# A change to a kernel

A Trainium2 kernel in Tile. Each change is traced through the code before it is run; then its result is given, and at the end why.

## The inputs

From the reference program:

~~~python
D_MODEL = 1024
BATCH = 1
SEQ = 512
DEPTH = 1
DEC_BATCH = 8
DEC_SEQ = 4
PAST_LEN = 256
PAGE_SIZE = 128
D_CONV = 512
CONV_WIDTH = 3
N_HEADS = 8
HEAD_DIM = 64
D_ATTN = N_HEADS * HEAD_DIM
Q_BLOCK = 128
N_GROUPS = 4
EXPERTS_PER_GROUP = 4
N_EXPERTS = N_GROUPS * EXPERTS_PER_GROUP
TOP_K = 2
D_EXPERT = 512
LN_EPS = 1e-5
DEEPNORM_ALPHA = (2 * DEPTH) ** 0.25
DEEPNORM_BETA = (8 * DEPTH) ** -0.25
N_IN = 3 * D_CONV + 3 * D_ATTN + N_HEADS + 2 * D_MODEL
SPLIT_POINTS = (D_CONV, 2 * D_CONV, 3 * D_CONV,
                3 * D_CONV + D_ATTN, 3 * D_CONV + 2 * D_ATTN, 3 * D_CONV + 3 * D_ATTN,
                3 * D_CONV + 3 * D_ATTN + N_HEADS, 3 * D_CONV + 3 * D_ATTN + N_HEADS + D_MODEL)
kernel_name = 'hybrid_conv_fox_hmoe_decode_step'
_drawn_inputs = setup_inputs
def setup_inputs(seed: int = 0) -> dict:
    key = jax.random.key(seed)
    ks = jax.random.split(key, 24)
    n_pages = PAST_LEN // PAGE_SIZE
    n_used = DEC_BATCH * n_pages
    n_pool = n_used + (n_used + 3) // 4
    f32 = jnp.float32
    nrm = lambda k, shape, s: jax.random.normal(k, shape, f32) * s
    page_table = jax.random.permutation(ks[0], n_pool)[:n_used].reshape(DEC_BATCH, n_pages).astype(jnp.int32)
    return {
        'x_prompt': nrm(ks[1], (BATCH, SEQ, D_MODEL), 1.0),
        'x_sample': nrm(ks[2], (DEC_BATCH, DEC_SEQ, D_MODEL), 1.0),
        'cache_k': nrm(ks[3], (DEPTH, n_pool, PAGE_SIZE, N_HEADS, HEAD_DIM), 1.0),
        'cache_v': nrm(ks[4], (DEPTH, n_pool, PAGE_SIZE, N_HEADS, HEAD_DIM), 1.0),
        'cache_logf': jax.nn.log_sigmoid(3.0 + nrm(ks[5], (DEPTH, n_pool, PAGE_SIZE, N_HEADS), 1.0)),
        'state_conv': nrm(ks[6], (DEPTH, DEC_BATCH, CONV_WIDTH - 1, D_CONV), 0.5),
        'page_table': page_table,
        'w_in': nrm(ks[7], (DEPTH, D_MODEL, N_IN), D_MODEL ** -0.5),
        'b_f': 3.0 + nrm(ks[8], (DEPTH, N_HEADS), 0.5),
        'conv_w': nrm(ks[9], (DEPTH, CONV_WIDTH, D_CONV), 0.5),
        'w_conv_out': nrm(ks[10], (DEPTH, D_CONV, D_MODEL), D_CONV ** -0.5),
        'w_attn_out': nrm(ks[11], (DEPTH, D_ATTN, D_MODEL), D_ATTN ** -0.5),
        'w_o': nrm(ks[12], (DEPTH, D_MODEL, D_MODEL), DEEPNORM_BETA * D_MODEL ** -0.5),
        'ln1_g': 1.0 + nrm(ks[13], (DEPTH, D_MODEL), 0.05),
        'ln1_b': nrm(ks[14], (DEPTH, D_MODEL), 0.02),
        'w_group': nrm(ks[15], (DEPTH, D_MODEL, N_GROUPS), D_MODEL ** -0.5),
        'w_router': nrm(ks[16], (DEPTH, D_MODEL, N_EXPERTS), D_MODEL ** -0.5),
        'w1': nrm(ks[17], (DEPTH, N_EXPERTS, D_MODEL, D_EXPERT), D_MODEL ** -0.5),
        'w3': nrm(ks[18], (DEPTH, N_EXPERTS, D_MODEL, D_EXPERT), D_MODEL ** -0.5),
        'w2': nrm(ks[19], (DEPTH, N_EXPERTS, D_EXPERT, D_MODEL), DEEPNORM_BETA * D_EXPERT ** -0.5),
        'ln2_g': 1.0 + nrm(ks[20], (DEPTH, D_MODEL), 0.05),
        'ln2_b': nrm(ks[21], (DEPTH, D_MODEL), 0.02),
    }
def setup_inputs(seed=0):
    import zlib
    import numpy as np
    out = dict(_drawn_inputs(seed))
    spreads = {}
    factors = {'cache_logf': 4.753, 'ln2_b': 2.755}
    for name, (base, spread) in spreads.items():
        noise = np.random.default_rng([zlib.crc32(name.encode()), seed]).standard_normal(out[name].shape)
        drawn = base * np.exp(spread * noise) if base else spread * noise
        out[name] = __import__('jax').numpy.asarray(drawn.astype(out[name].dtype))
    for name, factor in factors.items():
        out[name] = (out[name] * factor).astype(out[name].dtype)
    return out
~~~

## The kernel

This version passes the check below. Parts that the changes do not touch are left out, as marked.

~~~python
from contextlib import ExitStack
import concourse.bass as bass
import concourse.tile as tile
from concourse import mybir
from concourse._compat import with_exitstack
from concourse.masks import make_identity
import concourse._compat as _compat
def _quiet(msg, *args, **kwargs):
    kwargs.pop("level", None)
_compat.warn_once_per_call_stack = _quiet
_compat.log.warn_once_per_call_stack = _quiet
F32 = mybir.dt.float32
F32R = mybir.dt.float32r
BF = mybir.dt.bfloat16
I32 = mybir.dt.int32
AF = mybir.ActivationFunctionType
ALU = mybir.AluOpType
AX = mybir.AxisListType.X
PSUM = bass.MemoryType.PSUM
D = 1024
NPR = 512
NSM = 32
T = NPR + NSM
HT = T // 2
NT = 5
NH = 8
HD = 64
PG = 128
NE = 16
NG = 4
EG = 4
NR = NG + NE
DE = 512
EPS = 1e-5
ALPHA = 2.0 ** 0.25
CAP = 128
BIG = 1.0e30
FAR = 8192.0
NRB = 7
AHEAD = 5
THR0 = 16
YB = 3
NXG = 3
VW = 260
LATE = tuple(range(NRB + 6, NRB + 11))
C_XC, C_BG, C_CG, C_Q, C_K, C_V, C_FG, C_GA, C_GB = 0, 512, 1024, 1536, 2048, 2560, 3072, 3080, 4104
@with_exitstack
def layer_kernel(ctx: ExitStack, tc: tile.TileContext, i_, o_):
    nc = tc.nc
    mm = nc.tensor.matmul
    x_p = i_["x_prompt"].rearrange("a s d -> (a s) d")
    x_s = i_["x_sample"].rearrange("a s d -> (a s) d")
# ... lines 53 to 77 left out
    cs_o = o_[9].rearrange("l a r c -> (l a r) c")
    def rows_of(t):
        return 128 if t < 4 else NSM
    x1d = tc.dram_tile([T, D], F32, name="x1d")
    acc = tc.dram_tile([T, D], F32, name="acc")
    cdr = tc.dram_tile([NH, NPR], F32, name="cdr")
    const = ctx.enter_context(tc.tile_pool(name="const", bufs=1))
    base_p = ctx.enter_context(tc.tile_pool(name="basep", bufs=1))
    psum = ctx.enter_context(tc.tile_pool(name="psum", bufs=1, space=PSUM))
    ph1 = ExitStack()
    p1 = ph1.enter_context(tc.tile_pool(name="p1", bufs=1))
    def big(name, shape, dt=F32):
        return base_p.tile(shape, dt, name=name, tag="big", bufs=3)
    def ps_mm(name):
        return psum.tile([128, 2, 512], F32, name=name, tag="mm", bufs=2)
    def ps_s(name):
        return psum.tile([128, 512], F32, name=name, tag="s", bufs=2)
    def ps_t(name):
        return psum.tile([128, 4, 128], F32, name=name, tag="t", bufs=1)
    def ps_o(name):
        return psum.tile([128, 4, 128], F32, name=name, tag="o", bufs=1)
    def split(src, shape, name, eng=None):
        h = base_p.tile(shape, F32R, name=name + "h", tag="wh", bufs=4)
        l = base_p.tile(shape, F32R, name=name + "l", tag="wl", bufs=4)
        nc.scalar.activation(h, src, AF.Copy)
        (eng or nc.vector).tensor_sub(l, src, h.bitcast(F32))
        return h, l
    def mm3(out, ah, al, bh, bl, first, last):
        mm(out, al, bh, start=first, stop=False)
        mm(out, ah, bl, start=False, stop=False)
        mm(out, ah, bh, start=False, stop=last)
    ident = const.tile([128, 128], F32, name="ident")
    make_identity(nc, ident)
    def f8(name, dt=F32, shape=None):
        return p1.tile(shape or [128, 4, T], dt, name=name, tag="f8", bufs=5)
    def raw_tile(name, w=256):
        return base_p.tile([128, 8, w], F32, name=name, tag="raw", bufs=2)
    def raw_in(c0, name, w=256):
        r = raw_tile(name, w)
        nc.sync.dma_start(r, w_in[:, :, c0:c0 + w])
        return r
    xa = [f8(f"xa{a}", shape=[128, 2, D]) for a in range(3)]
    def x_in(t):
        n = rows_of(t)
        nc.sync.dma_start(xa[t // 2][:n, t % 2], x_p[t * 128:(t + 1) * 128, :] if t < 4 else x_s)
    x_in(0)
    rv = [raw_tile("wv0", VW)]
# ... lines 125 to 130 left out
    bfb = p1.tile([128, NH], F32, name="bfb")
    nc.gpsimd.dma_start(bfb, i_["b_f"].to_broadcast([128, NH]))
    cw = p1.tile([128, 3, 4], F32, name="cw")
    nc.gpsimd.dma_start(cw, i_["conv_w"].rearrange("l j (f p) -> p (l j) f", p=128),
                        allow_slow_non_contiguous=True)
    st_sb = p1.tile([16, 512], F32, name="st_sb", tag="stsb")
    nc.gpsimd.dma_start(st_sb, st_rows)
    ptb = p1.tile([128, 16], I32, name="ptb")
    nc.gpsimd.dma_start(ptb, ptab.rearrange("n j -> (n j)").unsqueeze(0).to_broadcast([128, 16]))
    pt16 = p1.tile([16, 1], I32, name="pt16")
    for j in range(2):
        nc.gpsimd.dma_start(pt16[8 * j:8 * j + 8, :], ptab[:, j:j + 1])
    wrr = const.tile([128, 8, NR], F32, name="wrr")
    nc.gpsimd.dma_start(wrr[:, :, :NG], w_g)
    nc.gpsimd.dma_start(wrr[:, :, NG:], w_r)
    gb = const.tile([128, 2, 8], F32, name="gb")
# ... lines 147 to 151 left out
    def x_feat(t):
        n = rows_of(t)
        cs = slice(t * 128, t * 128 + n)
        pm = ps_mm("xT").rearrange("p a (k c) -> p (a k) c", k=4)
        for k in range(8):
            nc.tensor.transpose(pm[:, k, :n], xa[t // 2][:n, t % 2, k * 128:(k + 1) * 128], ident[:n, :n])
        nc.scalar.activation(xth[:, :, cs], pm[:, :, :n], AF.Copy)
        nc.vector.tensor_sub(xtl[:, :, cs], pm[:, :, :n], xth[:, :, cs].bitcast(F32))
        if t == NT - 1:
            nc.vector.tensor_copy(smp, pm[:, :, :n])
    smp = const.tile([128, 8, NSM], F32, name="smp")
    sel = const.tile([128, NSM], F32, name="sel")
    halves = [(0, slice(0, HT)), (1, slice(HT, T))]
    def sample_rows(name, w_of, n, part):
        pm = ps_mm(name)
        for i in range(2):
            for c in range(4):
                k = 2 * c + i
                mm(pm[32 * c:32 * c + 32, 0, :n], smp[:, k], w_of(k), start=i == 0, stop=i == 1,
                   skip_group_check=True)
        nc.scalar.activation(part[:, :n], pm[:, 0, :n], AF.Copy)
        mm(pm[:NSM, 1, :n], sel, part[:, :n], start=True, stop=True)
        return pm[:NSM, 1, :n]
    v = p1.tile([128, NT, 512], F32, name="v")
    zf = p1.tile([128, NT, NH], F32, name="zf")
# ... lines 177 to 179 left out
    for un in range(2):
        hl = [split(rv[un][:, a:min(a + 3, 8)], [128, min(3, 8 - a), VW], "wv") for a in (0, 3, 6)]
        def w_of(k):
            return hl[k // 3][0][:, k % 3], hl[k // 3][1][:, k % 3]
        for t in (range(NT) if un == 0 else (4, 0, 1, 2, 3)):
            n = rows_of(t)
            if un == 0 and t + 1 < NT:
                x_feat(t + 1)
            if t < 4:
                pm = ps_mm("pv")
                ts = slice(t * 128, t * 128 + n)
                for k in range(8):
                    mm3(pm[:n, 0, :VW], xth[:, k, ts], xtl[:, k, ts], *w_of(k), k == 0, k == 7)
                pv = pm[:n, 0, :VW]
            else:
                part = p1.tile([128, VW], F32, name="vpart", tag="at_t", bufs=2)
                pv = sample_rows("pvs", lambda k: rv[un][:, k], VW, part)
            if un == 0:
                nc.scalar.activation(v[:n, t, :VW], pv, AF.Copy)
            else:
                nc.scalar.activation(v[:n, t, VW:], pv[:, :512 - VW], AF.Copy)
                nc.vector.tensor_add(zf[:n, t], pv[:, 512 - VW:], bfb[:n])
    nc.gpsimd.dma_start(vp_o.rearrange("(t p) c -> p t c", p=128), v[:, :4])
    nc.gpsimd.dma_start(vs_o, v[:NSM, 4])
    zz = zf.rearrange("p t h -> p (t h)")
    lft = p1.tile([128, NT, NH], F32, name="lft")
    def fs(name):
        return p1.tile([128, NT * NH], F32, name=name)
    az, ez, u, lu = fs("az"), fs("ez"), fs("uz"), fs("lu")
    nc.scalar.activation(az, zz, AF.Abs)
    nc.scalar.activation(ez, az, AF.Exp, scale=-1.0)
# ... lines 211 to 220 left out
    identb = const.tile([128, 128], BF, name="identb")
    nc.vector.tensor_copy(identb, ident)
    ones = p1.tile([128, 288], F32, name="ones")
    nc.gpsimd.memset(ones, 1.0)
    upto = p1.tile([128, 128], F32, name="upto")
    nc.gpsimd.affine_select(upto, ones[:, :128], pattern=[[1, 128]], compare_op=ALU.is_ge, fill=0.0,
                            base=0, channel_multiplier=-1)
    upto4 = p1.tile([NSM, NSM], F32, name="upto4")
# ... lines 229 to 231 left out
    cmask = p1.tile([128, 128], BF, name="cmask")
# ... lines 233 to 235 left out
    later = p1.tile([128, 128], F32, name="later")
    nc.gpsimd.affine_select(later, ones[:, :128], pattern=[[-1, 128]], compare_op=ALU.is_gt, fill=0.0,
                            base=0, channel_multiplier=1)
    before = const.tile([128, 128], BF, name="before")
    nc.gpsimd.affine_select(before, ones[:, :128], pattern=[[1, 128]], compare_op=ALU.is_gt, fill=0.0,
                            base=0, channel_multiplier=-1)
    onesb = const.tile([128, 128], BF, name="onesb")
    nc.gpsimd.memset(onesb, 1.0)
    rsel = p1.tile([NH, 4, NH, 4], F32, name="rsel")
# ... lines 245 to 247 left out
    prow = const.tile([128, 1], I32, name="prow")
    nc.gpsimd.iota(prow, pattern=[[0, 1]], base=0, channel_multiplier=1)
    pcol = const.tile([128, 1], F32, name="pcol")
    nc.vector.tensor_copy(pcol, prow)
    slot = const.tile([128, 128], BF, name="slot")
    nc.gpsimd.iota(slot, pattern=[[1, 128]], base=1, channel_multiplier=0,
                   allow_small_or_imprecise_dtypes=True)
    if CAP < 128:
        nc.vector.memset(slot[:, CAP:], -5.0)
    rn = p1.tile([128, 2], F32, name="rn")
    rni = p1.tile([128, 2], I32, name="rni")
# ... lines 259 to 261 left out
    coln = p1.tile([128, 2, 8, 4], F32, name="coln", tag="trc", bufs=2)
# ... lines 263 to 266 left out
    smask = p1.tile([128, 2, 32], BF, name="smask")
    for g in range(2):
        a = p1.tile([128, 32], F32, name="sma", tag="tra", bufs=2)
        b = p1.tile([128, 32], F32, name="smb", tag="trb", bufs=2)
# ... lines 271 to 276 left out
    pgi = p1.tile([128, 16], I32, name="pgi")
    nc.vector.tensor_scalar(pgi, ptb, float(PG), pcol, op0=ALU.mult, op1=ALU.add)
    pages = big("pages", [128, 8, 512])
    def page(rows, x, slot_):
        nc.gpsimd.indirect_dma_start(out=pages[:, slot_], out_offset=None, in_=rows,
                                     in_offset=bass.IndirectOffsetOnAxis(ap=pgi[:, x:x + 1], axis=0))
    for x in range(8):
        page(ck_rows, x, x)
    def proj_steps(wh, wl, box, name="pj"):
        pm = ps_mm(name)
        for hf, cs in halves:
            for k in range(8):
                mm3(pm[:, hf, :HT], wh[:, k], wl[:, k], xth[:, k, cs], xtl[:, k, cs], k == 0, k == 7)
                if k == 3:
                    yield
            if hf == 0:
                yield
        box.append(pm[:, :, :HT])
    def proj(wh, wl):
        box = []
        for _ in proj_steps(wh, wl, box):
            pass
        return box[0]
    def h2(ap):
        return ap.rearrange("p (a b) -> p a b", a=2)
    def cols(raw, c, name):
        return split(raw[:, :, c * 128:(c + 1) * 128], [128, 8, 128], name)
    qT, kT = f8("qT"), f8("kT")
    def qk_steps(un):
        raws = [raw_in(c0 + 256 * un, "wqk") for c0 in (C_Q, C_K)]
        for c in range(2):
            for dst, raw, sc in ((qT, raws[0], HD ** -0.5), (kT, raws[1], 1.0)):
                box = []
                yield from proj_steps(*cols(raw, c, "wqk"), box)
                nc.scalar.activation(h2(dst[:, 2 * un + c]), box[0], AF.Copy, scale=sc)
                yield
    stT = p1.tile([128, 4, 16], F32, name="stT")
    ych, ycl = f8("ych", F32R), f8("ycl", F32R)
    ctl = p1.tile([128, 4, 2 + 16], F32, name="ctl")
    def conv_steps():
        for un in range(2):
# ... lines 318 to 321 left out
            for c in range(2):
# ... lines 323 to 325 left out
                cg = p1.tile([128, T], F32, name="cg", tag="tra", bufs=2)
# ... lines 327 to 331 left out
                U = p1.tile([128, 2 + NPR + 48], F32, name="U", tag="trb", bufs=2)
# ... lines 333 to 339 left out
                V = p1.tile([128, T], F32, name="V", tag="trc", bufs=2)
# ... lines 341 to 353 left out
            for c in range(2):
# ... lines 355 to 357 left out
                V = vs[c]
# ... lines 359 to 362 left out
    def run(gen, n=10 ** 9):
        for _ in range(n):
            if next(gen, run) is run:
                return
# ... lines 367 to 375 left out
    cq = p1.tile([128, 4, NH], F32, name="cq")
    nc.vector.tensor_copy(cq.rearrange("p t h -> p (t h)"), cpv[:, :32])
    esb = p1.tile([NH, NSM], F32, name="esb")
# ... lines 379 to 382 left out
    nege = p1.tile([NH, NSM], F32, name="nege")
# ... lines 384 to 392 left out
    cc = p1.tile([NH, NPR], F32, name="cc", tag="stsb")
# ... lines 394 to 396 left out
    def later_steps():
        yield from qk_steps(1)
        yield from conv_steps()
    rest = later_steps()
    OT = f8("OT")
    ckbs = {}
    def scores(pr, i):
        if i == 0:
            ckbs[pr] = p1.tile([128, 2, NPR], F32, name="ckb", tag="ckb", bufs=2)
# ... lines 406 to 408 left out
        nm = p1.tile([128, 3, 2], F32, name="nm", tag="nm", bufs=4)
        out = []
        for hh in range(2):
            rs = slice(64 * hh, 64 * hh + 64)
            S = ps_s("S")
# ... lines 414 to 419 left out
            tt = p1.tile([128, 512], F32, name="at_t", tag="at_t", bufs=2)
# ... lines 421 to 423 left out
            pp = p1.tile([128, 512], F32, name="at_p", tag="at_p", bufs=4)
# ... lines 425 to 428 left out
        for hh in range(2):
            nc.vector.tensor_scalar(out[hh][:, :n], out[hh][:, :n], nm[:, 2, hh:hh + 1], None, op0=ALU.mult)
        return out
    def weights_t(i, pp):
        ptp = ps_mm("ptp")
        for hh in range(2):
            for j in range(i + 1):
                nc.tensor.transpose(ptp[:, hh, j * 128:(j + 1) * 128], pp[hh][:, j * 128:(j + 1) * 128], ident)
        pt = p1.tile([128, 2, 512], F32, name="at_pt", tag="at_pt", bufs=2)
        n = 128 * (i + 1)
        nc.scalar.activation(pt[:, :, :n], ptp[:, :, :n], AF.Copy)
        return pt
    def values(pr, i, pt):
        po = (ps_t if i % 2 else ps_o)("po")[:, 0]
        for j in range(i + 1):
            for hh in range(2):
                h = 2 * pr + hh
                mm(po[64 * hh:64 * hh + 64], v[:, j, h * HD:(h + 1) * HD], pt[:, hh, j * 128:(j + 1) * 128],
                   start=j == 0, stop=j == i, skip_group_check=True)
        nc.scalar.activation(OT[:, pr, i * 128:(i + 1) * 128], po, AF.Copy)
    jobs = [(pr, i) for pr in range(4) for i in range(4)]
    pp = scores(*jobs[0])
    for x, (pr, i) in enumerate(jobs):
        if x == 13:
            lg = p1.tile([16, PG, NH], F32, name="lg", tag="ckb", bufs=2)
# ... lines 454 to 465 left out
    lt = p1.tile([128, 16, NH], F32, name="lt", tag="lt")
# ... lines 467 to 473 left out
    dd = p1.tile([128, 2, 64], F32, name="dd", tag="dd")
    nc.vector.tensor_copy(dd, dps[:, 0].rearrange("p (a b) -> p a b", a=2))
    for g in range(2):
        tg = NPR + 16 * g
        qbd = p1.tile([128, 4, 4, 32], F32, name="qbd", tag="at_t", bufs=2)
# ... lines 479 to 485 left out
        eqr = p1.tile([NH, 4, NH, 4], F32, name="eqr", tag="eqr")
# ... lines 487 to 490 left out
        dde = p1.tile([128, 2, 32, 4], F32, name="dde", tag="dde")
# ... lines 492 to 494 left out
        S = ps_s("Ss")
# ... lines 496 to 503 left out
        for x in range(8):
# ... lines 505 to 509 left out
            kt = p1.tile([128, 4, 128], F32, name="kt", tag="at_pt", bufs=2)
# ... lines 511 to 516 left out
        nm = p1.tile([128, 3], F32, name="nms", tag="nm", bufs=4)
        nc.vector.tensor_reduce(nm[:, 0:1], S[:, :288], axis=AX, op=ALU.max, negate=True)
        pp = p1.tile([128, 288], F32, name="sp", tag="at_t", bufs=2)
# ... lines 520 to 526 left out
        pt = p1.tile([128, 3, 128], F32, name="spt", tag="at_pt", bufs=2)
# ... lines 528 to 530 left out
        po = ps_o("spo").rearrange("p a b -> p (a b)")
# ... lines 532 to 539 left out
        so = p1.tile([128, 512], F32, name="so", tag="at_p", bufs=4)
# ... lines 541 to 553 left out
    for t in range(NT):
# ... lines 555 to 558 left out
        ko = p1.tile([128, 4, 128], F32, name="ko", tag="at_pt", bufs=2)
# ... lines 560 to 567 left out
    cpo = p1.tile([2, 512], F32, name="cpo", tag="tra", bufs=2)
# ... lines 569 to 573 left out
    cso = p1.tile([16, 512], F32, name="cso", tag="tra", bufs=2)
    nc.vector.tensor_copy(cso, cps[:16].rearrange("p a b -> p (a b)"))
    nc.gpsimd.dma_start(cs_o, cso)
    def raw_4k(src, name, tag="raw"):
        r = base_p.tile([128, 4, 512], F32, name=name, tag=tag, bufs=2)
        nc.sync.dma_start(r, src)
        return r
    mix = big("mix", [128, 8, T])
    def branch(w_out, c_gate, sh, sl, first):
        for un in range(4):
# ... lines 584 to 587 left out
            for c in range(2):
# ... lines 589 to 591 left out
                e = p1.tile([128, T], F32, name="sg", tag="tra", bufs=2)
# ... lines 593 to 603 left out
                else:
                    nc.vector.tensor_mul(h2(e), h2(e), py[:, :, :HT])
                    nc.vector.tensor_add(mix[:, f], mix[:, f], e)
    branch(w_co, C_GA, ych, ycl, True)
    oth, otl = f8("oth", F32R), f8("otl", F32R)
    for f in range(4):
        nc.scalar.activation(oth[:, f], OT[:, f], AF.Copy)
        nc.vector.tensor_sub(otl[:, f], OT[:, f], oth[:, f].bitcast(F32))
    branch(w_ao, C_GB, oth, otl, False)
    mxh, mxl = big("mxh", [128, 8, T], F32R), big("mxl", [128, 8, T], F32R)
    for f in range(8):
        nc.scalar.activation(mxh[:, f], mix[:, f], AF.Copy)
        nc.vector.tensor_sub(mxl[:, f], mix[:, f], mxh[:, f].bitcast(F32))
    nc.vector.tensor_copy(smp, mix[:, :, NPR:])
    ph1.close()
    raw_o = [raw_4k(w_o[:, 4 * a:4 * a + 4, n * 512:(n + 1) * 512], "wo") for n in range(2) for a in range(2)]
    p2 = ctx.enter_context(tc.tile_pool(name="p2", bufs=1))
    rbig = big("rbig", [128, 4, D])
    xgs = []
    for b in range(NXG):
        xgs.append(p2.tile([128, D], F32, name=f"xg{b}"))
# ... lines 625 to 627 left out
    for t in range(4):
        nc.sync.dma_start(res[t], x_p[t * 128:(t + 1) * 128, :])
    x_load = nc.sync.dma_start(rsm[:NSM], x_s)
    def lnw(i, w):
        for a, nm_ in enumerate((f"ln{i}_g", f"ln{i}_b")):
            nc.sync.dma_start(w[a], i_[nm_].to_broadcast([128, D]))
        return w
    wr3 = p2.tile([128, 2, 8, 32], F32, name="wr3", tag="xgh", bufs=1)
# ... lines 636 to 640 left out
    def small(name, shape, dt=F32):
        return p2.tile([128] + shape, dt, name=name)
    def bc(ap, k):
        return ap.unsqueeze(len(ap.shape)).to_broadcast(list(ap.shape) + [k])
    order = (4, 0, 1, 2, 3)
# ... lines 646 to 654 left out
    stt = p2.tile([128, NT, 2, 6], F32, name="stt")
    mvs = p2.tile([128, NT, 5], F32, name="mvs")
    def ln_stats(z, n, t, a):
        nc.vector.bn_stats(stt[:n, t, a], z[:n, a * 512:(a + 1) * 512])
    def ln_scale(n, t, eps=EPS):
        m = mvs[:n, t]
        nc.vector.bn_aggr(m[:, 0:2], stt[:n, t])
        nc.vector.tensor_scalar(m[:, 2:3], m[:, 1:2], eps, None, op0=ALU.add)
        nc.scalar.activation(m[:, 2:3], m[:, 2:3], AF.Sqrt)
        nc.vector.reciprocal(m[:, 3:4], m[:, 2:3])
        return m
    def refine(m):
        v, r, q = m[:, 1:2], m[:, 3:4], m[:, 4:5]
        nc.vector.scalar_tensor_tensor(q, v, EPS / ALPHA ** 2, r, op0=ALU.add, op1=ALU.mult)
        nc.vector.scalar_tensor_tensor(q, q, -0.5, r, op0=ALU.mult, op1=ALU.mult)
        nc.vector.scalar_tensor_tensor(r, q, 1.5, r, op0=ALU.add, op1=ALU.mult)
    warm = p2.tile([128, 1], F32, name="warm")
    nc.vector.memset(warm, 1.0)
    def warm_sqrt():
        nc.scalar.activation(warm, warm, AF.Sqrt)
# ... lines 675 to 679 left out
    lpart = p2.tile([128, NT, 128], F32, name="lpart", tag="xgl", bufs=1)
# ... lines 681 to 684 left out
    def parts_of(x, n, cm=None):
# ... lines 686 to 690 left out
        zT = p2.tile([128, 4, 128], F32, name="zT", tag=("hh", "hl")[x % 2], bufs=1)
# ... lines 692 to 705 left out
        dv = p2.tile([128, 5, 4, 4], F32, name="dv", tag="dv", bufs=2)
# ... lines 707 to 719 left out
    def ln1_out(x):
# ... lines 721 to 723 left out
        x1 = p2.tile([128, D], F32, name="x1", tag="y", bufs=YB)
# ... lines 725 to 733 left out
        def start_acc():
            nc.sync.dma_start(acc[t * 128:t * 128 + m, :], x1[:m])
# ... lines 736 to 738 left out
    for n in range(2):
        cs = slice(n * 512, (n + 1) * 512)
        hl = []
# ... lines 742 to 745 left out
        for x, t in enumerate(order):
            if (n, x) == (0, 3):
                ones2 = p2.tile([128, 128], F32, name="ones2", tag="soh", bufs=2)
                nc.gpsimd.memset(ones2, 1.0)
                wsum = p2.tile([128, 2, 32], F32, name="wsum", tag="dv", bufs=2)
# ... lines 751 to 753 left out
                nc.vector.tensor_copy(cb.rearrange("p a j -> p (a j)"), pcb[:, :64])
            m = rows_of(t)
            if t < 4:
                pm = ps_mm("po")
                ts = slice(t * 128, t * 128 + m)
                for k in range(8):
                    wh, wl = hl[k // 2]
                    mm3(pm[:m, 0], mxh[:, k, ts], mxl[:, k, ts], wh[:, k % 2], wl[:, k % 2], k == 0, k == 7)
                po = pm[:m, 0]
            else:
                part = p2.tile([128, 512], F32, name="opart", tag="su", bufs=1)
                po = sample_rows("pos", lambda k: raw_o[2 * n + k // 4][:, k % 4], 512, part)
            nc.vector.scalar_tensor_tensor(res[t][:m, cs], res[t][:m, cs], ALPHA, po, op0=ALU.mult, op1=ALU.add)
            ln_stats(res[t], m, t, n)
            if n == 1:
                sc = ln_scale(m, t)
                cm = p2.tile([128, NR], F32, name="cm", tag="cm", bufs=2)
                nc.vector.tensor_scalar(cm[:m], cb[:m, 0, :NR], sc[:, 0:1], None, op0=ALU.mult)
                nc.vector.scalar_tensor_tensor(sc[:, 4:5], sc[:, 0:1], -1.0, sc[:, 3:4], op0=ALU.mult, op1=ALU.mult)
            if todo:
                todo.pop()()
            todo.append(lambda x=x, n=n: parts_of(x, n))
            if n == 1:
                def both(x=x, cm=cm):
                    parts_of(x, 1, cm)
                    if x < NT - 1:
                        ln1_out(x)()
# ... lines 781 to 786 left out
    pos = small("pos", [NT, NE], BF)
    nc.vector.scalar_tensor_tensor(pos.rearrange(flat), pps[:, :NT * NE], 1.0, asf.rearrange(flat),
                                   op0=ALU.add, op1=ALU.mult)
    gat = small("gat", [NE])
    gix = small("gix", [NE], I32)
    onehot = {}
    def onehots(e):
        oh = p2.tile([128, NT, 128], BF, name="soh", tag="soh", bufs=2)
        nc.vector.tensor_tensor(oh, slot.unsqueeze(1).to_broadcast([128, NT, 128]), bc(pos[:, :, e], 128),
                                op=ALU.is_equal)
        onehot[e] = oh
        return oh
    def to_index(e, me):
        nc.vector.tensor_scalar(gix[:, e:e + 1], me, FAR, None, op0=ALU.add)
    def place(e):
        pmt = ps_s("pmt")
        oh = onehots(e)
        for x in range(NT):
            mm(pmt[:, :5], oh[:, x], mv[:, x, e], start=x == 0, stop=x == NT - 1)
        me = p2.tile([128, 1], F32, name="me", tag="me", bufs=2)
        nc.vector.tensor_reduce(me, pmt[:, 0:2], axis=AX, op=ALU.add)
        to_index(e, me)
        nc.vector.tensor_reduce(gat[:, e:e + 1], pmt[:, 2:5], axis=AX, op=ALU.add)
    def gather(e):
        return nc.gpsimd.indirect_dma_start(out=xgs[e % NXG], out_offset=None, in_=x1d,
                                     in_offset=bass.IndirectOffsetOnAxis(ap=gix[:, e:e + 1], axis=0),
                                     bounds_check=T - 1, oob_is_err=False)
    def place_early(e):
        oh = onehots(e)
        pm0 = ps_s("pm0")
        for x in range(NT):
            for a in range(2):
                mm(pm0[:, :1], oh[:, x], tokc[:, x, a:a + 1], start=x + a == 0, stop=x + a == NT)
        to_index(e, pm0[:, :1])
        return gather(e)
    def gates_early(e):
        oh = onehot[e]
        pg0 = ps_s("pg0")
        for x in range(NT):
            mm(pg0[:, :3], oh[:, x], mv[:, x, e, 2:5], start=x == 0, stop=x == NT - 1)
        nc.vector.tensor_reduce(gat[:, e:e + 1], pg0[:, :3], axis=AX, op=ALU.add)
# ... lines 828 to 836 left out
    pick = p2.tile([128, NT, NE], F32, name="pick", tag="dv", bufs=2)
    m1, m2, gm = small("m1", [NT]), small("m2", [NT]), small("gm", [NT])
    nc.vector.tensor_mul(pick, oh1, el)
    nc.vector.tensor_reduce(m1, pick, axis=AX, op=ALU.add)
    nc.vector.tensor_mul(pick, oh2, el)
    nc.vector.tensor_reduce(m2, pick, axis=AX, op=ALU.add)
    ge = small("ge", [NT, 4])
    nc.vector.tensor_mul(ge, goh, gl)
    nc.vector.tensor_reduce(gm, ge, axis=AX, op=ALU.add)
# ... lines 846 to 848 left out
    nc.vector.tensor_reduce(pg, ge, axis=AX, op=ALU.add)
# ... lines 850 to 861 left out
    gr = p2.tile([128, NT, NE], F32, name="gr", tag="dv", bufs=2)
# ... lines 863 to 876 left out
    nc.vector.tensor_reduce(pmax, pos.rearrange(flat), axis=AX, op=ALU.max)
# ... lines 878 to 886 left out
    def raw_e(src, name):
        kind = ring_order[ring["n"] % len(ring_order)]
        ring["n"] += 1
        if kind == "big0":
            ring["big"] = big("wb", [128, 2, 4, 512])
        if kind[:3] == "big":
            r = ring["big"][:, int(kind[3])]
        elif kind == "raw":
            r = base_p.tile([128, 4, 512], F32, name=name, tag="raw", bufs=2)
        else:
            r = p2.tile([128, 4, 512], F32, name=name, tag="rawb", bufs=NRB)
        if ring["n"] in LATE:
            with tc.issue_after(first.ins):
                ld = nc.gpsimd.dma_start(r, src)
        elif ring["n"] == NRB + 5:
            with tc.issue_after(last_acc.written.ins):
                ld = nc.scalar.dma_start(r, src)
        else:
            with tc.issue_after(x_load.ins):
                ld = nc.sync.dma_start(r, src)
        loads.append(ld)
        if ring["n"] > THR0:
            tc.add_manual_dep(ld.ins, loads[-1 - AHEAD].ins.name,
                              mybir.DependencyInfo(mybir.DependencyClass.Sync, mybir.DependencyReason.DATA),
                              reason="bounded queue of weight loads")
        return r
    def pieces(raw, name):
        out = []
        for b in range(2):
            ring["p"] += 1
            out.append(split(raw[:, 2 * b:2 * b + 2], [128, 2, 512], name,
                             nc.gpsimd if ring["p"] <= 4 else None))
        return out
    def x_t(e):
        xh = p2.tile([128, 8, 128], F32R, name="xgh", tag="xgh", bufs=1)
        xl = p2.tile([128, 8, 128], F32R, name="xgl", tag="xgl", bufs=1)
        for q in range(2):
            pp = (ps_t if q == 0 else ps_o)("xgT")
            for k in range(4):
                nc.tensor.transpose(pp[:, k], xgs[e % NXG][:, (4 * q + k) * 128:(4 * q + k + 1) * 128], ident)
            sl = slice(4 * q, 4 * q + 4)
            nc.scalar.activation(xh[:, sl], pp, AF.Copy)
            nc.vector.tensor_sub(xl[:, sl], pp, xh[:, sl].bitcast(F32))
        return xh, xl
    def up(e, i, pab, xh, xl):
        for a in range(2):
            raw = raw_e((w1, w3)[i][:, e, 4 * a:4 * a + 4], "we")
            hl = pieces(raw, "we")
            for kk in range(4):
                k = 4 * a + kk
                wh, wl = hl[kk // 2]
                mm3(pab[:, i], xh[:, k], xl[:, k], wh[:, kk % 2], wl[:, kk % 2], k == 0, k == 7)
    def glu(pab):
        su = p2.tile([128, 512], F32, name="su", tag="su", bufs=1)
        nc.scalar.activation(su, pab[:, 0], AF.Silu)
        nc.vector.tensor_mul(su, su, pab[:, 1])
        return su
    def h_t(su):
        pp = ps_t("hT")
        for k in range(4):
            nc.tensor.transpose(pp[:, k], su[:, k * 128:(k + 1) * 128], ident)
        hh = p2.tile([128, 4, 128], F32R, name="hh", tag="hh", bufs=1)
        hl_ = p2.tile([128, 4, 128], F32R, name="hl", tag="hl", bufs=1)
        nc.scalar.activation(hh, pp, AF.Copy)
        nc.vector.tensor_sub(hl_, pp, hh.bitcast(F32))
        return hh, hl_
    def raw_down(e, n):
        return raw_e(w2[:, e, :, n * 512:(n + 1) * 512], "wd")
    def down_half(e, n, hh, hl_, raw=None):
        raw = raw or raw_down(e, n)
        hl = pieces(raw, "wd")
        py = ps_s("py")
        for k in range(4):
            wh, wl = hl[k // 2]
            mm3(py, hh[:, k], hl_[:, k], wh[:, k % 2], wl[:, k % 2], k == 0, k == 3)
        return py
    def down(e, hh, hl_):
        y = p2.tile([128, D], F32, name="y", tag="y", bufs=YB)
        for n in range(2):
            py = down_half(e, n, hh, hl_)
            nc.scalar.activation(y[:, n * 512:(n + 1) * 512], py, AF.Copy, scale=gat[:, e:e + 1])
        nc.gpsimd.indirect_dma_start(out=acc,
                                     out_offset=bass.IndirectOffsetOnAxis(ap=gix[:, e:e + 1], axis=0), in_=y, in_offset=None, bounds_check=T - 1, oob_is_err=False,
                                     compute_op=ALU.add)
    nxt = x_t(0)
    su = None
    for e in range(NE):
        pab = ps_mm("pab")
        cur = nxt
        up(e, 0, pab, *cur)
        if e == 0:
            for a in range(2):
                gates_early(a)
            for a in range(2, NXG + 1):
                place(a)
                gather(a)
        if su is not None:
            ht = h_t(su)
        up(e, 1, pab, *cur)
        if e + 1 < NE:
            nxt = x_t(e + 1)
        if e + 1 + NXG < NE:
            place(e + 1 + NXG)
            gather(e + 1 + NXG)
        if su is not None:
            down(e - 1, *ht)
        su = glu(pab)
        if e == NE // 2:
            top = nc.values_load(flagi[:1, 0:1], min_val=0, max_val=T)
    E = NE - 1
    ohp = psum.tile([128, NT, 128], BF, name="ohp", tag="o", bufs=1)
    for x in range(NT):
        nc.tensor.transpose(ohp[:, x], onehot[E][:, x], identb)
    ohT = p2.tile([128, NT, 128], F32R, name="ohT", tag="xgh", bufs=1)
    nc.vector.tensor_copy(ohT, ohp)
    lraw = [raw_down(E, n) for n in range(2)]
    zt = []
    for x, t in enumerate(order):
        if x % 2 == 0:
            zz = p2.tile([128, 2, D], F32, name="z", tag="rawb", bufs=NRB)
        zt.append(zz[:, x % 2])
        nc.sync.dma_start(zt[x][:rows_of(t)], acc[t * 128:t * 128 + rows_of(t), :])
    lw = p2.tile([128, 2, D], F32, name="lnw", tag="rawb", bufs=NRB)
    ln_g, ln_b = lnw(2, [lw[:, a] for a in range(2)])
    warm_sqrt()
    ht = h_t(su)
    yh = p2.tile([128, D], F32R, name="yh", tag="y", bufs=YB)
    yl = p2.tile([128, D], F32R, name="yl", tag="y", bufs=YB)
    for n in range(2):
        py = down_half(E, n, *ht, lraw[n])
        cs = slice(n * 512, (n + 1) * 512)
        nc.scalar.activation(yh[:, cs], py, AF.Copy, scale=gat[:, E:E + 1])
        nc.vector.scalar_tensor_tensor(yl[:, cs], py, gat[:, E:E + 1], yh[:, cs].bitcast(F32), op0=ALU.mult,
                                       op1=ALU.subtract)
    def finish(t, z):
        m = rows_of(t)
        for a in range(2):
            ln_stats(z, m, t, a)
        sc = ln_scale(m, t, EPS / ALPHA ** 2)
        refine(sc)
        nc.vector.scalar_tensor_tensor(sc[:, 4:5], sc[:, 0:1], -1.0, sc[:, 3:4], op0=ALU.mult, op1=ALU.mult)
        o = z
        nc.scalar.activation(o[:m], z[:m], AF.Identity, bias=sc[:, 4:5], scale=sc[:, 3:4])
        nc.vector.tensor_mul(o[:m], o[:m], ln_g[:m])
        nc.gpsimd.tensor_add(o[:m], o[:m], ln_b[:m])
        dst = y_p[t * 128:(t + 1) * 128, :] if t < 4 else y_s
        nc.sync.dma_start(dst, o[:m])
    for x, t in enumerate(order):
        m = rows_of(t)
        pz = ps_mm("pz")
        for n in range(2):
            cs = slice(n * 512, (n + 1) * 512)
            mm(pz[:m, n], ohT[:, x, :m], yl[:, cs], start=True, stop=False)
            mm(pz[:m, n], ohT[:, x, :m], yh[:, cs], start=False, stop=True)
        z3 = zt[x].rearrange("p (n c) -> p n c", n=2)
        nc.vector.tensor_add(z3[:m], z3[:m], pz[:m])
        finish(t, zt[x])
    with tc.If(top > CAP):
        yo = p2.tile([128, D], F32, name="yo", tag="xgl", bufs=1)
        nc.vector.tensor_add(yo, yh.bitcast(F32), yl.bitcast(F32))
        nc.gpsimd.indirect_dma_start(out=acc, out_offset=bass.IndirectOffsetOnAxis(ap=gix[:, E:E + 1], axis=0),
                                     in_=yo, in_offset=None, bounds_check=T - 1, oob_is_err=False,
                                     compute_op=ALU.add)
        govd = tc.dram_tile([NE, 128, NT], F32, name="govd")
        nc.sync.dma_start(govd.rearrange("e p t -> p t e"), over, allow_slow_non_contiguous=True)
        bo = big("bo", [128, 4, D])
        base = [bo[:, t] for t in range(4)] + [xgs[0]]
        for t in range(NT):
            m = rows_of(t)
            nc.sync.dma_start(base[t][:m], acc[t * 128:t * 128 + m, :])
        with tc.For_i(0, NE, 1) as e:
            gov = p2.tile([128, NT], F32, name="gov")
            nc.sync.dma_start(gov.unsqueeze(1), govd[bass.ds(e, 1)].rearrange("e p t -> p e t"))
            wup = []
            for w in (w1, w3):
                wt = big("wt", [128, 1, 8, 512])
                nc.sync.dma_start(wt, w[:, bass.ds(e, 1)])
                wup.append(wt)
            wdn = []
            for n in range(2):
                wt = p2.tile([128, 1, 4, 512], F32, name="wt2", tag="rawb", bufs=NRB)
                nc.sync.dma_start(wt, w2[:, bass.ds(e, 1), :, n * 512:(n + 1) * 512])
                wdn.append(wt)
            for t in range(NT):
                m = rows_of(t)
                xt = p2.tile([128, D], F32, name="xt", tag="xgl", bufs=1)
                nc.sync.dma_start(xt[:m], x1d[t * 128:t * 128 + m, :])
                xT = p2.tile([128, 8, 128], F32, name="xoT", tag="xgh", bufs=1)
                for q in range(2):
# ... lines 1076 to 1084 left out
                su = p2.tile([128, 512], F32, name="suo", tag="su", bufs=1)
# ... lines 1086 to 1090 left out
                hT = p2.tile([128, 4, 128], F32, name="hoT", tag="hh", bufs=1)
# ... lines 1092 to 1101 left out
_INS = ['x_prompt', 'x_sample', 'cache_k', 'cache_v', 'cache_logf', 'state_conv', 'page_table',
        'w_in', 'b_f', 'conv_w', 'w_conv_out', 'w_attn_out', 'w_o', 'ln1_g', 'ln1_b',
        'w_group', 'w_router', 'w1', 'w3', 'w2', 'ln2_g', 'ln2_b']
_OUTS = [((1, 512, 1024), 'float32'), ((8, 4, 1024), 'float32'),
# ... lines 1106 to 1108 left out
def kernel(**inputs):
# ... lines 1110 to 1116 left out
    for name in _INS:
        a = _np.ascontiguousarray(inputs[name])
        arrays[f"in_{name}_dram"] = a
        ins[name] = nc.dram_tensor(f"in_{name}_dram", a.shape, _mybir.dt.from_np(a.dtype), kind="ExternalInput").ap()
    for i, (shape, dtype) in enumerate(_OUTS):
        dt = _mybir.dt.from_np(_np.dtype(dtype))
        outs.append(nc.dram_tensor(f"out_{i}_dram", shape, dt, kind="ExternalOutput").ap())
# ... lines 1124 to 1128 left out
~~~

## The check

Each version is built for the chip and then run in the instruction-level simulator with its race detector on. The run must end, and the outputs must be finite and agree with the reference within bounds. A version can fail by a data race, a semaphore race, a deadlock, NaN or inf, wrong values, a read of memory that it has not written, or a refusal by the build. The simulator fills memory that was never written with NaN and refuses most reads of bytes that still belong to an earlier tile. Tile gives a tile its slot at its first write; tiles of one tag take their slots in the order in which the code first writes them, while other ready work may be reordered; a deadlock over slots is found when the kernel is built.

## Change 1, to the kernel above

~~~diff
--- before.py
+++ after.py
@@ -36,10 +36,11 @@
 CAP = 128
 BIG = 1.0e30
 FAR = 8192.0
-NRB = 7
+NRB = 8
+KC = 2
 AHEAD = 5
 THR0 = 16
-YB = 3
+YB = 2
 NXG = 3
 VW = 260
 LATE = tuple(range(NRB + 6, NRB + 11))
@@ -159,10 +160,10 @@
         nc.vector.tensor_sub(xtl[:, :, cs], pm[:, :, :n], xth[:, :, cs].bitcast(F32))
         if t == NT - 1:
             nc.vector.tensor_copy(smp, pm[:, :, :n])
-    smp = const.tile([128, 8, NSM], F32, name="smp")
+    smp = p1.tile([128, 8, NSM], F32, name="smp")
     sel = const.tile([128, NSM], F32, name="sel")
     halves = [(0, slice(0, HT)), (1, slice(HT, T))]
-    def sample_rows(name, w_of, n, part):
+    def sample_rows(name, smp, w_of, n, part):
         pm = ps_mm(name)
         for i in range(2):
             for c in range(4):
@@ -193,7 +194,7 @@
                 pv = pm[:n, 0, :VW]
             else:
                 part = p1.tile([128, VW], F32, name="vpart", tag="at_t", bufs=2)
-                pv = sample_rows("pvs", lambda k: rv[un][:, k], VW, part)
+                pv = sample_rows("pvs", smp, lambda k: rv[un][:, k], VW, part)
             if un == 0:
                 nc.scalar.activation(v[:n, t, :VW], pv, AF.Copy)
             else:
@@ -614,10 +615,11 @@
     for f in range(8):
         nc.scalar.activation(mxh[:, f], mix[:, f], AF.Copy)
         nc.vector.tensor_sub(mxl[:, f], mix[:, f], mxh[:, f].bitcast(F32))
-    nc.vector.tensor_copy(smp, mix[:, :, NPR:])
     ph1.close()
     raw_o = [raw_4k(w_o[:, 4 * a:4 * a + 4, n * 512:(n + 1) * 512], "wo") for n in range(2) for a in range(2)]
     p2 = ctx.enter_context(tc.tile_pool(name="p2", bufs=1))
+    msm = p2.tile([128, 8, NSM], F32, name="msm", tag="soh", bufs=2)
+    nc.vector.tensor_copy(msm, mix[:, :, NPR:])
     rbig = big("rbig", [128, 4, D])
     xgs = []
     for b in range(NXG):
@@ -762,7 +764,7 @@
                 po = pm[:m, 0]
             else:
                 part = p2.tile([128, 512], F32, name="opart", tag="su", bufs=1)
-                po = sample_rows("pos", lambda k: raw_o[2 * n + k // 4][:, k % 4], 512, part)
+                po = sample_rows("pos", msm, lambda k: raw_o[2 * n + k // 4][:, k % 4], 512, part)
             nc.vector.scalar_tensor_tensor(res[t][:m, cs], res[t][:m, cs], ALPHA, po, op0=ALU.mult, op1=ALU.add)
             ln_stats(res[t], m, t, n)
             if n == 1:
@@ -941,20 +943,23 @@
         nc.scalar.activation(su, pab[:, 0], AF.Silu)
         nc.vector.tensor_mul(su, su, pab[:, 1])
         return su
-    def h_t(su):
+    def h_t(su, tag=None):
         pp = ps_t("hT")
         for k in range(4):
             nc.tensor.transpose(pp[:, k], su[:, k * 128:(k + 1) * 128], ident)
-        hh = p2.tile([128, 4, 128], F32R, name="hh", tag="hh", bufs=1)
-        hl_ = p2.tile([128, 4, 128], F32R, name="hl", tag="hl", bufs=1)
+        if tag:
+            both = p2.tile([128, 8, 128], F32R, name="hhl", tag=tag, bufs=1)
+            hh, hl_ = both[:, :4], both[:, 4:]
+        else:
+            hh = p2.tile([128, 4, 128], F32R, name="hh", tag="hh", bufs=1)
+            hl_ = p2.tile([128, 4, 128], F32R, name="hl", tag="hl", bufs=1)
         nc.scalar.activation(hh, pp, AF.Copy)
         nc.vector.tensor_sub(hl_, pp, hh.bitcast(F32))
         return hh, hl_
     def raw_down(e, n):
         return raw_e(w2[:, e, :, n * 512:(n + 1) * 512], "wd")
-    def down_half(e, n, hh, hl_, raw=None):
-        raw = raw or raw_down(e, n)
-        hl = pieces(raw, "wd")
+    def down_half(e, n, hh, hl_):
+        hl = pieces(raw_down(e, n), "wd")
         py = ps_s("py")
         for k in range(4):
             wh, wl = hl[k // 2]
@@ -965,9 +970,28 @@
         for n in range(2):
             py = down_half(e, n, hh, hl_)
             nc.scalar.activation(y[:, n * 512:(n + 1) * 512], py, AF.Copy, scale=gat[:, e:e + 1])
-        nc.gpsimd.indirect_dma_start(out=acc,
-                                     out_offset=bass.IndirectOffsetOnAxis(ap=gix[:, e:e + 1], axis=0), in_=y, in_offset=None, bounds_check=T - 1, oob_is_err=False,
+        nc.gpsimd.indirect_dma_start(out=acc, out_offset=bass.IndirectOffsetOnAxis(ap=gix[:, e:e + 1], axis=0),
+                                     in_=y, in_offset=None, bounds_check=T - 1, oob_is_err=False,
                                      compute_op=ALU.add)
+    E0 = NE - KC
+    yhl, ohT = {}, {}
+    def onehots_t(e):
+        if not ohT:
+            ohT["all"] = p2.tile([128, KC, NT, 128], F32R, name="ohT", tag="rawb", bufs=NRB)
+        ohp = psum.tile([128, NT, 128], BF, name="ohp", tag="o", bufs=1)
+        for x in range(NT):
+            nc.tensor.transpose(ohp[:, x], onehot[e][:, x], identb)
+        ohT[e] = ohT["all"][:, e - E0]
+        nc.vector.tensor_copy(ohT[e], ohp)
+    def down_kept(e, hh, hl_):
+        yhl[e] = p2.tile([128, 2, D], F32R, name="yhl", tag="rawb", bufs=NRB)
+        yh, yl = yhl[e][:, 0], yhl[e][:, 1]
+        for n in range(2):
+            py = down_half(e, n, hh, hl_)
+            cs = slice(n * 512, (n + 1) * 512)
+            nc.scalar.activation(yh[:, cs], py, AF.Copy, scale=gat[:, e:e + 1])
+            nc.vector.scalar_tensor_tensor(yl[:, cs], py, gat[:, e:e + 1], yh[:, cs].bitcast(F32), op0=ALU.mult,
+                                           op1=ALU.subtract)
     nxt = x_t(0)
     su = None
     for e in range(NE):
@@ -988,36 +1012,29 @@
         if e + 1 + NXG < NE:
             place(e + 1 + NXG)
             gather(e + 1 + NXG)
+        if e == NE - 1:
+            su = glu(pab)
+            ht2 = h_t(su, "xgl")
         if su is not None:
-            down(e - 1, *ht)
-        su = glu(pab)
+            (down if e - 1 < E0 else down_kept)(e - 1, *ht)
+        if e < NE - 1:
+            su = glu(pab)
+        if e >= E0:
+            onehots_t(e)
         if e == NE // 2:
             top = nc.values_load(flagi[:1, 0:1], min_val=0, max_val=T)
-    E = NE - 1
-    ohp = psum.tile([128, NT, 128], BF, name="ohp", tag="o", bufs=1)
+    zt = []
+    def z_load(x):
+        t = order[x]
+        if x % 2 == 0:
+            zt.append(p2.tile([128, 2, D], F32, name="z", tag="rawb", bufs=NRB))
+        nc.sync.dma_start(zt[-1][:rows_of(t), x % 2], acc[t * 128:t * 128 + rows_of(t), :])
+    down_kept(NE - 1, *ht2)
     for x in range(NT):
-        nc.tensor.transpose(ohp[:, x], onehot[E][:, x], identb)
-    ohT = p2.tile([128, NT, 128], F32R, name="ohT", tag="xgh", bufs=1)
-    nc.vector.tensor_copy(ohT, ohp)
-    lraw = [raw_down(E, n) for n in range(2)]
-    zt = []
-    for x, t in enumerate(order):
-        if x % 2 == 0:
-            zz = p2.tile([128, 2, D], F32, name="z", tag="rawb", bufs=NRB)
-        zt.append(zz[:, x % 2])
-        nc.sync.dma_start(zt[x][:rows_of(t)], acc[t * 128:t * 128 + rows_of(t), :])
+        z_load(x)
     lw = p2.tile([128, 2, D], F32, name="lnw", tag="rawb", bufs=NRB)
     ln_g, ln_b = lnw(2, [lw[:, a] for a in range(2)])
     warm_sqrt()
-    ht = h_t(su)
-    yh = p2.tile([128, D], F32R, name="yh", tag="y", bufs=YB)
-    yl = p2.tile([128, D], F32R, name="yl", tag="y", bufs=YB)
-    for n in range(2):
-        py = down_half(E, n, *ht, lraw[n])
-        cs = slice(n * 512, (n + 1) * 512)
-        nc.scalar.activation(yh[:, cs], py, AF.Copy, scale=gat[:, E:E + 1])
-        nc.vector.scalar_tensor_tensor(yl[:, cs], py, gat[:, E:E + 1], yh[:, cs].bitcast(F32), op0=ALU.mult,
-                                       op1=ALU.subtract)
     def finish(t, z):
         m = rows_of(t)
         for a in range(2):
@@ -1034,19 +1051,22 @@
     for x, t in enumerate(order):
         m = rows_of(t)
         pz = ps_mm("pz")
-        for n in range(2):
-            cs = slice(n * 512, (n + 1) * 512)
-            mm(pz[:m, n], ohT[:, x, :m], yl[:, cs], start=True, stop=False)
-            mm(pz[:m, n], ohT[:, x, :m], yh[:, cs], start=False, stop=True)
-        z3 = zt[x].rearrange("p (n c) -> p n c", n=2)
+        for e in range(E0, NE):
+            for n in range(2):
+                cs = slice(n * 512, (n + 1) * 512)
+                mm(pz[:m, n], ohT[e][:, x, :m], yhl[e][:, 1, cs], start=e == E0, stop=False)
+                mm(pz[:m, n], ohT[e][:, x, :m], yhl[e][:, 0, cs], start=False, stop=e == NE - 1)
+        z = zt[x // 2][:, x % 2]
+        z3 = z.rearrange("p (n c) -> p n c", n=2)
         nc.vector.tensor_add(z3[:m], z3[:m], pz[:m])
-        finish(t, zt[x])
+        finish(t, z)
     with tc.If(top > CAP):
-        yo = p2.tile([128, D], F32, name="yo", tag="xgl", bufs=1)
-        nc.vector.tensor_add(yo, yh.bitcast(F32), yl.bitcast(F32))
-        nc.gpsimd.indirect_dma_start(out=acc, out_offset=bass.IndirectOffsetOnAxis(ap=gix[:, E:E + 1], axis=0),
-                                     in_=yo, in_offset=None, bounds_check=T - 1, oob_is_err=False,
-                                     compute_op=ALU.add)
+        for e in range(E0, NE):
+            yo = p2.tile([128, D], F32, name="yo", tag="xgl", bufs=1)
+            nc.vector.tensor_add(yo, yhl[e][:, 0].bitcast(F32), yhl[e][:, 1].bitcast(F32))
+            nc.gpsimd.indirect_dma_start(out=acc, out_offset=bass.IndirectOffsetOnAxis(ap=gix[:, e:e + 1], axis=0),
+                                         in_=yo, in_offset=None, bounds_check=T - 1, oob_is_err=False,
+                                         compute_op=ALU.add)
         govd = tc.dram_tile([NE, 128, NT], F32, name="govd")
         nc.sync.dma_start(govd.rearrange("e p t -> p t e"), over, allow_slow_non_contiguous=True)
         bo = big("bo", [128, 4, D])
@@ -1064,7 +1084,7 @@
                 wup.append(wt)
             wdn = []
             for n in range(2):
-                wt = p2.tile([128, 1, 4, 512], F32, name="wt2", tag="rawb", bufs=NRB)
+                wt = base_p.tile([128, 1, 4, 512], F32, name="wt2", tag="raw", bufs=2)
                 nc.sync.dma_start(wt, w2[:, bass.ds(e, 1), :, n * 512:(n + 1) * 512])
                 wdn.append(wt)
             for t in range(NT):
~~~

### Trace

1. The diff, in order.
   - Constants: `NRB` 7→8, `YB` 3→2, new `KC = 2`. `LATE` becomes 14..18 and the scalar-issued load becomes number 13.
   - `smp` moves from `const` to `p1`, and `sample_rows` takes it as a parameter.
   - `msm` is a `p2` tile on tag `soh`, copied from `mix` after `ph1.close()`.
   - `h_t` gains a tag. `down_half` loses `raw`.
   - `onehots_t` and `down_kept` are new, with `ohT` and `yhl` on tag `rawb`.
   - The end of the expert loop is reordered: `ht2` goes on tag `xgl`, and z loads come from `z_load`.
   - `pz` sums two experts into two PSUM banks.
   - The `If` scatters two experts, and `wt2` moves to `raw` in `base_p`.

2. `smp`: who writes and reads it? `x_feat(4)` writes it, and both `pvs` calls read it, all before `ph1.close()`. The later reader now gets `msm`. `nc.vector.tensor_copy(msm, mix[:, :, NPR:])` fills all 8x32 columns before the loop that calls `sample_rows("pos", msm, ...)`. Closed by that copy.

3. Is `mix` still held when `msm` is copied? The `big` order up to `rbig` is xth, xtl, pages, mix, mxh, mxl, rbig over three slots. Then `mix` takes pages' slot and `rbig` takes mix's. The copy stands before `rbig`'s first write, and Tile's release of `mix` includes it because it reads `mix`.

4. `soh` has two slots. `msm` is 8*32*4 = 1024 bytes; a one-hot is 5*128*2 = 1280, so the tag does not grow. The first-write order printed is msm, ones2 at (0,3), then one-hots. The last read of `msm` is at n=1, x=0, and the one-hots are written after that loop. No cycle shows.

5. Does `onehot[14]` survive? `place(14)` runs at e=10 and `place(15)` at e=11; these are the last two one-hots and fill both slots. `onehots_t(14)` at e=14 and `onehots_t(15)` at e=15 read live tiles.

6. Space after `p1` closes: one more `rawb` slot (+8192), one fewer `y` (-4096), `smp` out of `const` (-1024). The net is +3072 bytes.
   - Printed `base_p`: 3*17408 + 2*8320 + 4*4096 + 4*4096 = 101632.
   - Printed large `p2` tags: xg 12288, rawb 65536, xgh and xgl 8192, y 8192, hh and hl 4096, su 2048, soh 2560, together 102912.
   - `const` is about 2.5 to 3 KiB.
   - This leaves roughly 5 KiB below the 212992 bytes that the Trainium skill gives as about usable, for `dv` and the small tiles. Those printed are tens to hundreds of bytes each. Lines 625 to 627 and others are unseen, so the total cannot be formed. It is tight and stays a residual risk.

7. `YB = 2`: does any step need three `y` tiles? `down` holds one until its scatter. In `ln1_out`, `x1` is held until `start_acc` stores it. The order of the deferred stores is partly left out, so it cannot be settled. Five `x1` tiles already had to turn over three slots. The former `yh` and `yl` pair has left this tag.

8. The loop's end, by hand.
   - e=13: `down(12)`, then glu.
   - e=14: `h_t(su13)`, up, `x_t(15)`, `down(13)` since 13 < 14, glu, `onehots_t(14)`.
   - e=15: `h_t(su14)` gives `ht` in hh/hl. After up, `su = glu(pab)` and `ht2 = h_t(su, "xgl")`. Then `down_kept(14, *ht)` and `onehots_t(15)`. After the loop comes `down_kept(15, *ht2)`.
   - Experts 0..13 are scattered and 14 and 15 are kept; none is lost or doubled.

9. Is `xgl` free for `hhl`? Its holder is expert 15's `xl`, last read in `up(15, 1)`, on which `glu` depends anyway. Size is 8*128*4 = 4096, the same as `xl`. `su` has one slot: `su14`'s readers are the transposes emitted before up(15,1), so `su15` waits only on earlier work.

10. `rawb` slots: could the tag deadlock?
    - Long-lived: `ohT` (2*5*128*4 = 5120 bytes), `yhl[14]`, `yhl[15]` (8192 each), three z tiles, `lw`. That is seven of eight.
    - Before z begins only three are pinned, leaving five slots for weight loads.
    - In `down_kept`, `yhl` is first written after half 0's load and matmuls and before half 1's load. Half 0's raw is read by its split, which needs no later slot.
    - `ohT` waits only on older raws. With `wt2` gone from the tag, the `If` asks for no `rawb` slot. Closed: 7 ≤ 8.

11. The ring: loads number 4 + 15*6 + 2 = 96, the same count as before. `ring_order` is left out. `LATE` and the scalar load shift with `NRB`. Load 18 waits on load 13 through `loads[-1 - AHEAD]`; load 13 is on the scalar queue after `last_acc`, all earlier in code. Every slot that a late Pool load wants belongs to an older tile, and the Pool splits cover only four pieces, raws 1 and 2. No cycle shows.

12. `acc` order: the z loads are written after `down(13)`'s scatter. The Trainium skill says DMAs need the earlier one's completion semaphore; Tile tracks `acc` as a `dram_tile` and supplies that wait. `z_load` puts x=0,1 in tile 0, 2,3 in tile 1 and 4 in tile 2, and `zt[x // 2][:, x % 2]` reads the same places, rows `:m` only.

13. `pz`: n=0 and n=1 lie in separate 2 KiB banks. For each n the order is yl14 (start), yh14, yl15, yh15 (stop). The skill says a first matmul clears its whole bank; with one group per bank, the interleaving over n clears nothing of the other. Both operands are F32R, and contraction is over 128 slots. `ohT` slices are filled by copies at e=14 and e=15, and `yhl` halves by both n trips.

14. `ohp` holds 5*128*2 = 1280 bytes, within one bank, with a BF input and identity. `gat[:, 14]` and `gat[:, 15]` come from `place`.

15. The `If`: two scatters through `yo` on one `xgl` slot, the second waiting for the first's DMA. `wt2` takes 8192 of the 8320-byte `raw` slots, two tiles for two buffers. `bo` plus two `wt` fill the three `big` slots. `lw` stays live in `rawb`, where nothing new is asked.

16. Weighing: no printed line gives a fault. The riskiest new access is the set of long-lived `rawb` tiles, closed by the count of seven live among eight with `wt2` moved away. What remains is space and the unseen `x1` turnover under two `y` slots. A pass is forecast.

Verdict before the run: it passes the check (chance of passing: 77 in 100).

### Result

The version passed the check.

## Why change 1 passed

A near version deadlocked:

~~~text
DeadlockException: Deadlock detected!
Tile soh_6989 (needed by I-6990, InstTensorTensor from kernel.py::797) is waiting for a slot of tag 'soh' (without tag= or offset=, a tile's tag is its name) of pool 'p2' (bufs=2); all of that tag's slots are held by soh_6624, soh_6806.
Tile weh_7061 (needed by I-7063, InstActivation from kernel.py::103) is waiting for a slot of tag 'wh' of pool 'basep' (bufs=4); all of that tag's slots are held by wdh_7006, wdh_7010, wdh_7030, wdh_7034.
Tile xgT_7331 (needed by I-7332, InstMatmult from kernel.py::928) is waiting for a slot of tag 'o' of pool 'psum' (bufs=1); all of that tag's slots are held by xgT_7165.
[cut]
~~~

From that version to this one:

~~~diff
--- before.py
+++ after.py
@@ -38,5 +38,5 @@
 FAR = 8192.0
 NRB = 8
-KC = 3
+KC = 2
 AHEAD = 5
 THR0 = 16
~~~

The tightest place is the `soh` tag: two slots, and `onehots_t(e)` reads `onehot[e]` long after `place(e)` wrote it. With `KC = 2`, `E0` is 14, so the kept one-hots are 14 (placed at e=10) and 15 (placed at e=11). They are the last two tiles of the tag, and no later printed line asks for a slot. `KC = 2` is the line that keeps this right.

With `KC = 3`, `E0` is 13. At e=11, `place(15)` asks for a third slot while 13 and 14 hold both. One-hot 13 is freed only by its transposes in `onehots_t(13)`, at e=13. The message reports this: a `soh` tile needed by an `InstTensorTensor` waits, both slots held.

The other waits likely follow from the code. The `pmt` of `place(15)` precedes the `py` tiles of `down(10)` in tag `s`, and tiles of one tag are first written in code order. So `down(10)` stalls with four `wdh` pieces holding `wh`, the next `weh` waits, and the `ohp` of `onehots_t(13)` stands behind the waiting `xgT` in tag `o`. The message does not name the experts.

The deciding rule, that a tile takes its slot at its first write and that tiles of one tag are first written in code order, comes from the check's text; the message shows the held slots. Behaviour on a chip is not run.

The trace in hindsight. The forecast was right. Step 5 decided it: `place(14)` at e=10 and `place(15)` at e=11 are the last one-hots and fill both `soh` slots. It did not say what a third kept expert would do. Recounted and agreeing: 101632 and 102912 bytes, net 3072, 96 loads, seven of eight `rawb` slots. Step 6 left the space total open and step 7 the `x1` turnover under `YB = 2`, both on left-out lines; the pass settles both for this build. Step 11 rested partly on the unprinted `ring_order`.

To carry over. When a change keeps a rotating tile for a late read, count the tiles of its tag that must be held at once before that read, and check that they fit in the tag's slots.
